# A change to a kernel

A Trainium2 kernel in raw Bass. Each change is traced through the code before it is run; then its result is given, and at the end why.

## The inputs

From the reference program:

~~~python
D_MODEL = 1024
BATCH = 1
SEQ = 256
DEPTH = 2
HEAD_DIM = 64
BLOCK_Q = 128
ROPE_THETA = 10000.0
RMS_EPS = 1e-6
NEG_INF = -1e30
D_FF = 2816
NSA_HEADS = 8
NSA_KV_HEADS = 2
CMP_BLOCK = 32
CMP_STRIDE = 16
CMP_HIDDEN = 256
SLC_BLOCK = 64
N_SELECT = 16
NSA_WINDOW = 512
FORCE_SCORE = 1e9
SWA_HEADS = 8
SWA_KV_HEADS = 2
SWA_WINDOW = 128
FOX_HEADS = 8
MLA_HEADS = 8
MLA_Q_RANK = 256
MLA_KV_RANK = 128
MLA_NOPE_DIM = 64
MLA_ROPE_DIM = 32
MLA_V_DIM = 64
NSA_Q_COLS = NSA_HEADS * HEAD_DIM
NSA_KV_COLS = NSA_KV_HEADS * HEAD_DIM
NSA_GATE_COLS = 3 * NSA_HEADS
SWA_Q_COLS = SWA_HEADS * HEAD_DIM
SWA_KV_COLS = SWA_KV_HEADS * HEAD_DIM
EVEN_SPLITS = (NSA_Q_COLS,) + (NSA_KV_COLS,) * 6 + (NSA_GATE_COLS, SWA_Q_COLS, SWA_KV_COLS, SWA_KV_COLS)
EVEN_IN_COLS = sum(EVEN_SPLITS)
EVEN_OUT_COLS = NSA_Q_COLS + SWA_Q_COLS
FOX_COLS = FOX_HEADS * HEAD_DIM
ODD_SPLITS = (FOX_COLS, FOX_COLS, FOX_COLS, FOX_HEADS, MLA_Q_RANK, MLA_KV_RANK, MLA_ROPE_DIM)
~~~

The reference program's inputs, by name, type and shape:

~~~text
x: float32 [1, 256, 1024]
l0_ffn1_norm: float32 [1024]
l0_ffn1_w_gate: float32 [1024, 2816]
l0_ffn1_w_up: float32 [1024, 2816]
l0_ffn1_w_down: float32 [2816, 1024]
l0_mix_norm: float32 [1024]
l0_w_in: float32 [1024, 2072]
l0_nsa_gate_b: float32 [24]
l0_nsa_q_norm: float32 [64]
l0_nsa_kc_norm: float32 [64]
l0_nsa_ks_norm: float32 [64]
l0_nsa_kw_norm: float32 [64]
l0_cmp_pos_k: float32 [32, 64]
l0_cmp_pos_v: float32 [32, 64]
l0_cmpk_w1: float32 [2048, 256]
l0_cmpk_w2: float32 [256, 64]
l0_cmpv_w1: float32 [2048, 256]
l0_cmpv_w2: float32 [256, 64]
l0_swa_q_norm: float32 [64]
l0_swa_k_norm: float32 [64]
l0_swa_sinks: float32 [8]
l0_w_out: float32 [1024, 1024]
l0_ffn2_norm: float32 [1024]
l0_ffn2_w_gate: float32 [1024, 2816]
l0_ffn2_w_up: float32 [1024, 2816]
l0_ffn2_w_down: float32 [2816, 1024]
l1_ffn1_norm: float32 [1024]
l1_ffn1_w_gate: float32 [1024, 2816]
l1_ffn1_w_up: float32 [1024, 2816]
l1_ffn1_w_down: float32 [2816, 1024]
l1_mix_norm: float32 [1024]
l1_w_in: float32 [1024, 1960]
l1_fox_f_bias: float32 [8]
l1_fox_q_norm: float32 [64]
l1_fox_k_norm: float32 [64]
l1_mla_q_a_norm: float32 [256]
l1_mla_w_q_b: float32 [256, 768]
l1_mla_kv_a_norm: float32 [128]
l1_mla_w_kv_b: float32 [128, 1024]
l1_mla_q_norm: float32 [96]
l1_mla_k_norm: float32 [96]
l1_w_out: float32 [1024, 1024]
l1_ffn2_norm: float32 [1024]
l1_ffn2_w_gate: float32 [1024, 2816]
l1_ffn2_w_up: float32 [1024, 2816]
l1_ffn2_w_down: float32 [2816, 1024]
~~~

## The kernel

This version passes the check below. Parts that the changes do not touch are left out, as marked.

~~~python
from contextlib import ExitStack
import numpy as np
import concourse.bass as bass
from concourse import mybir
F32 = mybir.dt.float32
F32R = mybir.dt.float32r
BF16 = mybir.dt.bfloat16
ALU = mybir.AluOpType
ACT = mybir.ActivationFunctionType
AX = mybir.AxisListType
P = 128
SEQ = 256
NT = SEQ // P
D = 1024
DC = D // P
FF = 2816
STEP = 256
NSTEP = FF // STEP
HD = 64
EPS = 1e-6
BIG = 1e30
NCMP = 15
CMPH = 256
CB, CS = 32, 16
UNIT = 2048
RAW, SPLIT = 3, 6
LEAD = 4
FFN_UNITS = 3 * NSTEP
# ... lines 29 to 32 left out
NPROJ = len(M0_PROJ)
M0_OUT = NPROJ + 4
M0_UNITS = M0_OUT + 4
M1_OUT = len(M1_PROJ) + 2
M1_UNITS = M1_OUT + 4
# ... lines 38 to 41 left out
U_M0 = FFN_UNITS
U_M1 = 3 * FFN_UNITS + M0_UNITS
# ... lines 44 to 48 left out
T_BANK = (4, 4, 0, 4, 4, 0)
# ... lines 50 to 60 left out
COLS = {}
# ... lines 62 to 66 left out
    _at += _w
COLS_W = _at
# ... lines 69 to 75 stand in the diff
OUT_OF = {2: 0, 3: 1, 4: 2, 5: 3, 6: 4, 7: 5, 8: 6, 9: 7}
M0_CHAINS = [(1, 0, 4, 0, None), (2, 1, 4, 0, None), (8, 1, 2, 1, 0), (9, 2, 2, 2, 1), (10, 3, 4, 3, None), (11, 0, 4, 3, None), (12, 1, 2, 4, 2)]
M0_TJOBS = [(0, "rot"), (0, "gain"), (1, "rot"), (1, "gain"), (2, "rot"), (3, "rot"), (4, "rot"), (5, "rot"), (6, "rot")]
M1_CHAINS = [("cq", 0, 1), ("ckv", 0, 1), ("q", 0, 2), ("mq", 0, 3), ("mq", 1, 3), ("q", 1, 4), ("mk", 0, 5), ("k", 0, 6), ("mk", 1, 5), ("k", 1, 7)]
def trunk(nc, A, out):
    ctx = ExitStack()
    with ctx:
        def sem(name):
            return ctx.enter_context(nc.semaphore(name))
# ... lines 85 to 88 left out
        def at(name, shape, dt=F32, offset=None):
            size = int(np.prod(shape[1:])) * (2 if dt == BF16 else 4)
# ... lines 91 to 95 left out
        raw = [at(f"raw{i}", [P, UNIT]) for i in range(RAW)]
        w_at = place[0]
        w_hi = [at(f"w_hi{i}", [P, UNIT], F32R) for i in range(SPLIT)]
        w_lo = [at(f"w_lo{i}", [P, UNIT], F32R) for i in range(SPLIT)]
# ... lines 100 to 209 left out
        par_loaded = sem("par_loaded")
        rows_loaded = sem("rows_loaded")
# ... lines 212 to 217 stand in the diff
        rstd_ready = sem("rstd_ready")
        xn_ready = sem("xn_ready")
# ... lines 220 to 223 left out
        mul_done = sem("mul_done")
# ... lines 225 to 301 left out
            return j // JOBS, int(b > 0), slice(0, 4) if b == 0 else slice(b - 1, 4, 2)
        def of_heads(sl, g):
# ... lines 304 to 309 stand in the diff
            hi, lo = (oA_hi, oA_lo) if e < 6 else (oB_hi, oB_lo)
            c = 2 * (e % 2)
# ... lines 312 to 315 left out
        downs = [A[n + "w_down"].rearrange("(c p) n -> p c n", p=P) for n, _ in ffn_names]
        def down_index(j):
            return 3 * j + 4 if j < NSTEP - 1 else 3 * NSTEP - 1
        def heads4(ap, h, w):
            return ap.rearrange("p t (h d) -> p t h d", d=w)[:, :, 0:h, :]
        @block.sync
        def _(sp):
# ... lines 323 to 345 stand in the diff
            def mixer(u0, w_in, spans, others, w_out, order):
                w = w_in.rearrange("(k p) n -> p k n", p=P)
                parts = [(w[:, :, c:c + n], n) for c, n in spans]
# ... lines 349 to 351 left out
                parts += [(wo[:, 2 * e:2 * e + 2, :], D) for e in order]
                for n, (src, inner) in enumerate(parts):
                    u = u0 + n
                    load(u, slot(u, src.shape[1] * inner, inner), src).then_inc(raw_loaded[u % RAW], 16)
            ffn(0)
            w1k, w1v = (A[n].rearrange("(c p) n -> p c n", p=P) for n in ("l0_cmpk_w1", "l0_cmpv_w1"))
            mixer(U_M0, A["l0_w_in"], M0_COLS,
# ... lines 359 to 367 left out
            for i, (t, c0, c1) in enumerate(X_PARTS):
                sp.wait_ge(x_updated, 5 * N_PARTS + i + 1)
                sp.dma_start(ov[:, t, c0:c1], x[:, t, c0:c1]).then_inc(out_stored, 16)
            sp.wait_ge(out_stored, 16 * N_PARTS)
        @block.gpsimd
        def _(pool):
            steps = [0]
            def link(ins):
                steps[0] += 1
                ins.then_inc(g_step, 1)
                pool.wait_ge(g_step, steps[0])
            def norm(m):
                for t in range(NT):
# ... lines 381 to 383 left out
                    else:
                        pool.wait_ge(sq_done, N_PARTS * m + 3)
                        link(nc.gpsimd.tensor_tensor(ms[:, m, 1:2], ms[:, m, 1:2], ms[:, m, 2:3], ALU.add))
                        total = ms[:, m, 1:2]
# ... lines 388 to 393 stand in the diff
            def mixer0():
                for n, (u, bank, h, rope, value) in enumerate(M0_CHAINS):
# ... lines 396 to 398 left out
                    src = nat[n % 2][:, :, 0:w]
# ... lines 400 to 402 left out
                    nc.gpsimd.tensor_tensor(t2[:, :, 0:w], src, src, ALU.mult).then_inc(hsq_done, 1)
# ... lines 404 to 406 left out
                    for half in range(2):
# ... lines 408 to 417 left out
            def mixer1():
                c0 = len(M0_CHAINS)
                m = 0
                for n, (what, part, _) in enumerate(M1_CHAINS):
                    width, cnt = {"cq": (256, 2), "ckv": (P, 2), "q": (HD, 8), "k": (HD, 8), "mq": (96, 8), "mk": (96, 8)}[what]
                    pool.wait_ge(hss_done, c0 + n + 1)
                    inverse_rms(srs[:, n % 4, :], ssq2[:, n % 4, :], ssq[:, n % 4, :], width, cnt, hrs_ready)
                    if what in ("mq", "mk"):
                        m += 1
                        pool.wait_ge(hn_ready, c0 + m)
# ... lines 428 to 430 left out
                        for half in range(2):
                            a, b = (16 * half, 16 - 16 * half)
# ... lines 433 to 436 left out
            pool.wait_ge(pool_const, 1)
# ... lines 438 to 465 stand in the diff
                ins.then_inc(a_step, 1)
                act.wait_ge(a_step, steps[0])
            def norm(m):
                for i, (t, c0, c1) in enumerate(X_PARTS):
# ... lines 470 to 472 left out
                        act.wait_ge(x_updated, N_PARTS * (m - 1) + i + 1)
# ... lines 474 to 480 stand in the diff
                        act.wait_ge(xT_ready, 4 * m + c // 2 + 1)
                    src = ps[:, T_BANK[m] + c // 2, (c % 2) * SEQ:(c % 2 + 1) * SEQ]
                    nc.scalar.activation(h_hi[:, c, :], src, ACT.Copy, scale=gain_col(m, c)).then_inc(hhi_ready, 1)
            def ffn(f, last):
                u0 = U_FFN[f]
                def step(j, js):
# ... lines 487 to 495 stand in the diff
                    up = u0 + (3 * js + 1 if js else 2)
                    done = 11 * f + js + 1
                    if not isinstance(j, int):
                        up, done = 6 * j + up, 2 * j + done
                    act.wait_ge(unit_done, up)
                    nc.scalar.activation(sg[:, :].rearrange("p (b n) -> p b n", b=2), ps[:, bank:bank + 2, 0:SEQ],
                                         ACT.Silu).then_inc(silu_done, 1)
                    act.wait_ge(mul_done, done)
                    nc.scalar.activation(a_hi[:, js % 2, :, :].rearrange("p b n -> p (b n)"), act_v[:, :],
                                         ACT.Copy).then_inc(ahi_ready, 1)
                    next_split(2)
                step(0, 0)
                n_loop = (NSTEP - 1) // 2 - (1 if last else 0)
                with act.Fori(0, n_loop) as i:
# ... lines 510 to 528 left out
            def att_evac(j):
# ... lines 530 to 532 left out
                nc.scalar.activation(pT[j % PT_RING][:, :], ps[:, 6 + j % T_RING, :], ACT.Copy).then_inc(pT_ready, 1)
            def att_out(j):
                e = ends_output(j)
# ... lines 536 to 549 stand in the diff
                    if j + 3 < j1:
                        att_exp(j + 3)
                att_out(j1 - 1)
            def copy_T(job_bank, dst):
                nc.scalar.activation(dst, ps[:, job_bank, :], ACT.Copy).then_inc(hT_ready, 1)
            def mixer0():
                u0 = U_M0
# ... lines 557 to 561 left out
                def rows_out(n):
                    u, bank, h, rope, value = M0_CHAINS[n]
                    act.wait_ge(unit_done, u0 + u + 1)
                    src = ps[:, bank, :].rearrange("p (t n) -> p t n", t=NT)
# ... lines 566 to 571 left out
                def w_split(n):
                    if n in M0_EXACT:
                        copy_half(u0 + n)
                    else:
                        split_list(u0, M0_SIZES, n)
# ... lines 577 to 581 left out
                act.wait_ge(unit_done, u0 + 4)
                nc.scalar.activation(gateT[:, :], ps[0:24, 0, 0:SEQ], ACT.Copy).then_inc(gateT_ready, 1)
# ... lines 584 to 593 left out
                act.wait_ge(unit_done, u0 + 8)
# ... lines 595 to 598 left out
                nc.scalar.activation(kcv[:, :], ps[0:NCMP, 4, 0:256], ACT.Copy).then_inc(kcv_ready, 1)
# ... lines 600 to 602 left out
                nc.scalar.activation(kcT[:, :, 0:NCMP], ps[:, 7, 0:32].rearrange("p (g c) -> p g c", g=2)[:, :, 0:NCMP],
                                     ACT.Copy).then_inc(kcT_ready, 1)
# ... lines 605 to 615 left out
                for b in range(4):
                    act.wait_ge(pcT_done, b + 1)
# ... lines 618 to 625 stand in the diff
                o0 = len(M0_TJOBS)
                c0 = len(M0_CHAINS)
                free = [0]
                def rows_out(n):
                    what, part, u = M1_CHAINS[n]
                    act.wait_ge(unit_done, u0 + u + 1)
                    if what in ("mq", "mk"):
                        z = natm[part]
                        if what == "mk":
                            act.wait_ge(mT_done, part + 1)
                            kv = ps[:, 4 + 2 * part:6 + 2 * part, :].rearrange("p t (h d) -> p t h d", d=P)
                            for t in range(NT):
                                nc.scalar.activation(heads4(z[:, :, :], 4, 96)[:, t, :, 0:HD], kv[:, t, :, 0:HD], ACT.Copy)
                                nc.scalar.activation(heads4(z[:, :, :], 4, 96)[:, t, :, HD:96], kr[:, t, None, :].to_broadcast([P, 4, 32]), ACT.Copy)
                                ins = nc.scalar.activation(vm[:, t, 4 * part:4 * part + 4, :], kv[:, t, :, HD:P], ACT.Copy)
                            link(ins)
                            src = z[:, :, :]
                        else:
                            src = ps[:, 4 + 2 * part:6 + 2 * part, 0:384]
                            nc.scalar.activation(z[:, :, :], src, ACT.Copy)
                        act.wait_ge(hss_done, c0 + n)
                        nc.scalar.activation(sq1[:, :, :], src, ACT.Square).then_inc(hsq_done, 1)
                        return
                    b = M1_PROJ.index(u) % 2
                    if what == "cq":
                        src = ps[:, 1, :].rearrange("p (t n) -> p t n", t=NT)[:, :, 88:96]
                        nc.scalar.activation(nat1[3][:, :, 248:256], src, ACT.Copy)
                        nc.scalar.activation(sq1[:, :, 248:256], src, ACT.Square).then_inc(hsq_done, 1)
# ... lines 654 to 656 left out
                    src = ps[:, b, :].rearrange("p (t n) -> p t n", t=NT)
                    dst = nat1[{"cq": 3, "ckv": 2, "q": part, "k": 2 + part}[what]]
# ... lines 659 to 663 left out
                    nc.scalar.activation(dst[:, :, 0:w], src[:, :, at_:at_ + w], ACT.Copy).then_inc(bank_free, 1)
                    act.wait_ge(bank_free, free[0])
                    act.wait_ge(hss_done, c0 + n)
                    nc.scalar.activation(sq1[:, :, 0:w], dst[:, :, 0:w], ACT.Square).then_inc(hsq_done, 1)
                def values_out(u):
                    act.wait_ge(unit_done, u0 + u + 1)
# ... lines 670 to 682 left out
                def m_evac(n):
                    act.wait_ge(mT_done, n + 1)
                    dst = (qmT if n < 2 else kmT)[:, 4 * (n % 2):4 * (n % 2) + 4, :]
                    nc.scalar.activation(dst.rearrange("p (b h) t -> p b (h t)", b=2), ps[0:96, 2:4, :], ACT.Copy).then_inc(mT_ready, 1)
                def w_split(n):
                    split_list(u0, M1_SIZES, n)
                w_split(4)
                act.wait_ge(unit_done, u0 + 1)
                src = ps[:, 0, :].rearrange("p (t n) -> p t n", t=NT)
                nc.scalar.activation(nat1[3][:, :, 0:248], src[:, :, 8:256], ACT.Copy)
                nc.scalar.activation(f_raw[:, :, :], src[:, :, 0:8], ACT.Copy)
                nc.scalar.activation(sq1[:, :, 0:248], src[:, :, 8:256], ACT.Square).then_inc(nat_ready, 1)
# ... lines 695 to 719 left out
                values_out(9)
                for j in range(4):
# ... lines 722 to 729 stand in the diff
            norm(0)
# ... lines 731 to 737 stand in the diff
            nc.scalar.activation(mask1[:, P:2 * P], tab[:, T_CAUSAL:T_CAUSAL + P], ACT.Copy)
            nc.scalar.activation(mask1w[:, P:2 * P], tab[:, T_CAUSAL:T_CAUSAL + P], ACT.Copy)
            nc.scalar.activation(mask1w[:, 0:P], tab[:, T_BAND:T_BAND + P], ACT.Copy).then_inc(cast_ready, 1)
# ... lines 741 to 752 left out
        def _(dve):
            steps = [0]
            def link(ins):
# ... lines 756 to 773 stand in the diff
            def norm(m):
                for c in range(DC):
                    dve.wait_ge(hhi_ready, DC * m + 2 * (c // 2) + 2)
                    src = ps[:, T_BANK[m] + c // 2, (c % 2) * SEQ:(c % 2 + 1) * SEQ]
                    nc.vector.scalar_tensor_tensor(out=h_lo[:, c, :], in0=src, scalar=gain_col(m, c), in1=h_hi[:, c, :].bitcast(F32),
                                                   op0=ALU.mult, op1=ALU.subtract).then_inc(hlo_ready, 1)
            def add_to_x(m, bank, scale, last_unit):
                for i, (t, c0, c1) in enumerate(X_PARTS):
                    if i < N_PARTS - 1:
                        dve.wait_ge(acc_ready, (N_PARTS - 1) * m + i + 1)
                    else:
                        dve.wait_ge(unit_done, last_unit + 1)
                    b0, b1 = bank + 2 * t + c0 // 512, bank + 2 * t + c1 // 512
                    nc.vector.scalar_tensor_tensor(out=x[:, t, c0:c1], in0=ps[:, b0:b1, :].rearrange("p b n -> p (b n)"), scalar=scale,
                                                   in1=x[:, t, c0:c1], op0=ALU.mult, op1=ALU.add).then_inc(x_updated, 1)
                    if m < 5 and c1 == D:
                        norm_rows(m + 1, t)
            def ffn(f, last):
                u0 = U_FFN[f]
                def step(j, js):
                    loop = not isinstance(j, int)
# ... lines 795 to 803 stand in the diff
                    done = 11 * f + js + 1
                    if loop:
                        done = 2 * j + done
                    if loop or done > 1:
                        dve.wait_ge(alo_ready, done - 1)
                    dve.wait_ge(silu_done, done)
                    nc.vector.tensor_tensor(act_v[:, :].rearrange("p (b n) -> p b n", b=2), sg[:, :].rearrange("p (b n) -> p b n", b=2),
                                            ps[:, bank:bank + 2, SEQ:2 * SEQ], ALU.mult).then_inc(mul_done, 1)
                    dve.wait_ge(ahi_ready, done)
                    nc.vector.tensor_tensor(a_lo[:, js % 2, :, :].rearrange("p b n -> p (b n)"), act_v[:, :],
                                            a_hi[:, js % 2, :, :].rearrange("p b n -> p (b n)").bitcast(F32),
                                            ALU.subtract).then_inc(alo_ready, 1)
# ... lines 816 to 846 left out
            def att_scale(j):
# ... lines 848 to 853 left out
                if kind == SWA:
                    dve.wait_ge(esink_ready, j - 4 * JOBS + 1)
                    link(nc.vector.tensor_tensor(den2[:, s, 0:n], den[:, s, 0:n], esink[:, s, 0:n], ALU.add))
                    d = den2
                link(nc.vector.reciprocal(rden[:, s, 0:n], d[:, s, 0:n]))
                r = rden
                if kind in (SLC, WIN):
                    gv = gate[:, :].rearrange("p (t h b) -> p t h b", t=NT, b=3)[:, qt, of_heads(hs, g), 1 if kind == SLC else 2]
                    link(nc.vector.tensor_tensor(gden[:, s, 0:n], rden[:, s, 0:n], gv, ALU.mult))
# ... lines 863 to 865 left out
            def att_out(j):
                e = ends_output(j)
                if e is not None:
                    dve.wait_ge(ohi_ready, e + 1)
# ... lines 870 to 886 stand in the diff
            def mixer0():
                u0 = U_M0
                dve.wait_ge(rows_loaded, 32)
                link(nc.vector.tensor_scalar(row("l0_nsa_q_norm"), row("l0_nsa_q_norm"), 0.125, None, ALU.mult))
# ... lines 891 to 898 left out
                link(nc.vector.tensor_scalar(nsink[:, :], row("l0_swa_sinks"), -1.0, None, ALU.mult))
                def build_flat():
                    dve.wait_ge(unit_done, u0 + 1)
                    for m, name in enumerate(("l0_cmp_pos_k", "l0_cmp_pos_v")):
                        c0 = COLS[name][0]
                        for g in range(2):
                            tok = ps[g * HD:(g + 1) * HD, 4, m * SEQ:(m + 1) * SEQ].rearrange("p (b j) -> p j b", j=CS)
                            for jj in range(2):
                                for b0 in range(2):
                                    src = tok[:, jj:CS:2, b0:b0 + NCMP]
# ... lines 909 to 912 left out
                def chain(n):
# ... lines 914 to 925 left out
                    dst = heads4(t1[n % 2][:, :, :], h, HD)
# ... lines 927 to 971 left out
                def w_split(n):
                    if n in M0_EXACT:
                        copy_half(u0 + n)
                    else:
                        split_list(u0, M0_SIZES, n)
# ... lines 977 to 990 left out
                link(nc.vector.tensor_scalar(gden1[:, :], gden1[:, :], 1.0, None, ALU.add))
                link(nc.vector.reciprocal(gate[:, :], gden1[:, :]))
# ... lines 993 to 999 left out
                compressed_probabilities()
# ... lines 1001 to 1008 stand in the diff
                u0 = U_M1
                c0 = len(M0_CHAINS)
# ... lines 1011 to 1018 left out
                link(ins)
# ... lines 1020 to 1022 left out
                def sums(n):
                    what, part, _ = M1_CHAINS[n]
                    dve.wait_ge(hsq_done, c0 + n + 1)
                    if what in ("cq", "ckv"):
                        w = 256 if what == "cq" else P
                        dst, src = ssq[:, n % 4, 0:NT], sq1[:, :, 0:w]
                    else:
                        w = 96 if what in ("mq", "mk") else HD
                        dst, src = ssq[:, n % 4, :].rearrange("p (t h) -> p t h", t=NT), heads4(sq1[:, :, 0:4 * w], 4, w)
                    nc.vector.tensor_reduce(dst, src, AX.X, ALU.add).then_inc(hss_done, 1)
                def scaled(n):
                    what, part, _ = M1_CHAINS[n]
                    dve.wait_ge(hrs_ready, c0 + n + 1)
# ... lines 1036 to 1050 left out
                def rotated(n, m):
                    what, part, _ = M1_CHAINS[n]
                    z = heads4(natm[part][:, :, :], 4, 96)
                    dve.wait_ge(hn_ready, c0 + m + 1)
                    dve.wait_ge(rot2_ready, c0 + m + 1)
# ... lines 1056 to 1069 left out
                def w_split(n):
                    split_list(u0, M1_SIZES, n)
                w_split(4)
                dve.wait_ge(nat_ready, c0 + 1)
# ... lines 1074 to 1078 left out
                nc.vector.scalar_tensor_tensor(out=lf[:, :, :].rearrange("p t h -> p (t h)"), in0=fz[:, :], scalar=0.0, in1=fl[:, :],
                                               op0=ALU.min, op1=ALU.subtract).then_inc(lf_ready, 1)
# ... lines 1081 to 1108 left out
                sums(9)
                scaled(9)
# ... lines 1111 to 1128 stand in the diff
            norm(2)
            ffn(1, False)
# ... lines 1131 to 1137 left out
        def _(pe):
            def passes(dst, lhs, rhs, start, stop):
                nc.tensor.matmul(dst, lhs[0], rhs[0], start=start, stop=False)
                nc.tensor.matmul(dst, lhs[0], rhs[1], start=False, stop=False)
# ... lines 1142 to 1153 left out
            def down_tile(us, lhs, bank, t, start=False, stop=False):
                w = wslot(us, UNIT, D)
                for half in range(2):
                    for c in range(2):
                        ins = passes(ps[:, bank + 2 * t + half, :], tuple(v[:, c, t * P:(t + 1) * P] for v in lhs),
                                     tuple(v[:, c, half * 512:(half + 1) * 512] for v in w),
                                     start and c == 0, stop and c == 1)
                    if stop and (t, half) in ((0, 1), (1, 0)):
                        ins.then_inc(acc_ready, 1)
                return ins
            def down(us, lhs, bank, start=False):
# ... lines 1165 to 1173 stand in the diff
                down_tile(us + 1, lhs_b, bank, 1, stop=True).then_inc(unit_done, 1)
            def ffn(f):
                u0 = U_FFN[f]
                m = NORM_FFN[f]
                def gate_up(j, js):
                    bank = 4 + 2 * (js % 2)
                    u = u0 + (3 * js - 1 if js else 0)
                    loop = not isinstance(j, int)
                    if loop:
                        pe.wait_ge(mul_done, 2 * j + max(NSTEP * f + js - 1, 1))
                    elif js:
# ... lines 1185 to 1191 stand in the diff
                                if js == 0 and n == 0:
                                    pe.wait_ge(hlo_ready, DC * m + max(k + 1, 2 * b + 2))
                                ins = passes(ps[:, bank + b, n * SEQ:(n + 1) * SEQ], tuple(v[:, k, b * P:(b + 1) * P] for v in w),
                                             (h_hi[:, k, :], h_lo[:, k, :]), k == 0, k == DC - 1)
                        ins.then_inc(unit_done, 1)
                def activations(js):
                    return a_hi[:, js % 2, :, :], a_lo[:, js % 2, :, :]
# ... lines 1199 to 1205 stand in the diff
                for b in range(4):
                    nc.tensor.matmul(ps[:, b, :], zero_b[:, :], zero_b[:, 0:1].to_broadcast([P, 512]), start=True, stop=False)
                with pe.Fori(0, (NSTEP - 3) // 2) as i:
                    for half in range(2):
                        gate_up(i, 1 + half)
                        down_step(i, half)
                gate_up(NSTEP - 2, NSTEP - 2)
                down_step(NSTEP - 3, NSTEP - 3)
                gate_up(NSTEP - 1, NSTEP - 1)
                pe.wait_ge(alo_ready, NSTEP * f + NSTEP - 1)
                down_last(u0 + down_index(NSTEP - 2), activations(NSTEP - 2), activations(NSTEP - 1), 0,
                          lambda: pe.wait_ge(alo_ready, NSTEP * (f + 1)))
# ... lines 1218 to 1235 left out
            def att_head(j, i, n, end):
# ... lines 1237 to 1240 left out
                dst = ps[:, 2 + j % QK_RING, n * keys:(n + 1) * keys]
# ... lines 1242 to 1289 left out
            def attention(a0, a1, before_loop=None):
                j0, j1 = JOBS * a0, JOBS * a1
                for j in range(j0, j0 + 3):
                    att_qk(j)
                    att_qk_odd(j)
                if before_loop:
                    before_loop()
                for j in range(j0, j1):
                    if j + 3 < j1:
                        att_qk(j + 3)
                    att_pT(j)
                    if j + 3 < j1:
                        att_qk_odd(j + 3)
                    if j > j0:
                        att_pv(j - 1)
# ... lines 1305 to 1311 stand in the diff
                        between()
                    for k in range(DC):
                        if us == U_M1 and t == 0:
                            pe.wait_ge(hlo_ready, DC * NORM_M1 + k + 1)
                        ins = passes(ps[:, bank, t * 256:t * 256 + width], tuple(v[:, k, t * P:(t + 1) * P] for v in (h_hi, h_lo)),
                                     tuple(v[:, k, :] for v in w), k == 0, k == DC - 1)
                ins.then_inc(unit_done, 1)
# ... lines 1319 to 1325 stand in the diff
                down_last(u0 + first + 2, parts(2), parts(3), 4, lambda: None)
            def mixer0():
                u0 = U_M0
                def tjob(j):
# ... lines 1330 to 1333 left out
                    src = t1[n % 2] if what == "rot" and M0_CHAINS[n][2] == 4 else qg
                    for c in range(2):
                        for t in range(NT):
                            ins = nc.tensor.transpose(ps[:, 5 + j % 2, c * SEQ + t * P:c * SEQ + (t + 1) * P],
                                                      src[:, t, c * P:(c + 1) * P], ident)
                    ins.then_inc(hT_done, 1)
                def proj(u):
# ... lines 1341 to 1348 left out
                    bank = [c[1] for c in M0_CHAINS if c[0] == u][0]
                    project(u0, u, M0_COLS[M0_PROJ.index(u)][1], bank)
# ... lines 1351 to 1357 stand in the diff
                            ins = nc.tensor.matmul(ps[:, 2 + half, m * 32:m * 32 + 30], w[c // 4][:, c % 4, half * P:(half + 1) * P],
# ... lines 1359 to 1365 stand in the diff
                        pe.wait_ge(hlo_ready, DC * NORM_M0 + max(k + 1, 2))
                        ins = passes(ps[:, 4, m * SEQ:(m + 1) * SEQ], tuple(v[:, k, m * P:(m + 1) * P] for v in w),
                                     (h_hi[:, k, :], h_lo[:, k, :]), k == 0, k == DC - 1)
                ins.then_inc(unit_done, 1)
# ... lines 1370 to 1376 stand in the diff
                ins.then_inc(unit_done, 1)
# ... lines 1378 to 1439 left out
            def mixer1():
                u0 = U_M1
                c0 = len(M0_CHAINS)
                o0 = len(M0_TJOBS)
                def proj(u, between=None):
                    i = M1_PROJ.index(u)
                    if u == 2:
                        pe.wait_ge(nat_ready, c0 + 1)
# ... lines 1448 to 1450 left out
                def c_T(n):
                    pe.wait_ge(rot_ready, c0 + n + 1)
# ... lines 1453 to 1466 left out
                proj(1)
                proj(2)
# ... lines 1469 to 1475 stand in the diff
                        for c in range(2):
                            ins = passes(ps[:, 4 + 2 * half + t, 0:384], tuple(v[:, c, t * P:(t + 1) * P] for v in (cq_hi, cq_lo)),
                                         tuple(v[:, c, half * 384:(half + 1) * 384] for v in w), c == 0, c == 1)
                ins.then_inc(unit_done, 1)
# ... lines 1480 to 1486 stand in the diff
                        ins = passes(ps[:, 4 + 2 * half + t, :], (ckv_hi[:, t * P:(t + 1) * P], ckv_lo[:, t * P:(t + 1) * P]),
                                     tuple(v[:, 0, half * 512:(half + 1) * 512] for v in w), True, True)
                ins.then_inc(unit_done, 1)
# ... lines 1490 to 1493 left out
                for j in range(4):
                    pe.wait_ge(rot_ready, c0 + 2 + j + 1)
                    if j == 2:
                        pe.wait_ge(nat_ready, c0 + 3)
# ... lines 1498 to 1505 left out
                pe.wait_ge(nat_ready, c0 + 2)
# ... lines 1507 to 1551 left out
def kernel(**inputs):
# ... lines 1553 to 1561 left out
    A = {}
    for name, a in arrays.items():
        A[name] = nc.dram_tensor(name, a.shape, mybir.dt.from_np(a.dtype), kind="ExternalInput").ap()
# ... lines 1565 to 1568 left out
~~~

## The check

Each version is built for the chip and then run in the instruction-level simulator with its race detector on. The run must end, and the outputs must be finite and agree with the reference within bounds. A version can fail by a data race, a semaphore race, a deadlock, NaN or inf, wrong values, a read of memory that it has not written, or a refusal by the build. The simulator fills memory that was never written with NaN and refuses most reads of bytes that still belong to an earlier tile.

## Change 1, to the kernel above

~~~diff
--- before.py
+++ after.py
@@ -69,7 +69,8 @@
 A_M0, A_M1, A_END = 0, 6, 10
 SLC, WIN, SWA, FOX, MLA = range(5)
 ATT = [(SLC, 0), (SLC, 1), (WIN, 0), (WIN, 1), (SWA, 0), (SWA, 1), (MLA, 0), (MLA, 1), (FOX, 0), (FOX, 1)]
-SPLIT_EVERY = 2
+M0_POOL, M1_POOL = 3, 3
+POOL_UNITS = [*range(U_M0 + M0_OUT, U_M0 + M0_OUT + M0_POOL), *range(U_M1 + M1_OUT, U_M1 + M1_OUT + M1_POOL)]
 FOX_T_BANK = (6, 7, 1, 3)
 JOBS = 3
 QK_RING, T_RING, PT_RING = 4, 2, 5
@@ -212,6 +213,7 @@
         raw_loaded = [sem(f"raw_loaded{i}") for i in range(RAW)]
         hi_ready = sem("hi_ready")
         lo_ready = sem("lo_ready")
+        pool_split = sem("pool_split")
         unit_done = sem("unit_done")
         x_updated = sem("x_updated")
         sq_done = sem("sq_done")
@@ -304,6 +306,13 @@
             return slice(4 * g + sl.start, 4 * g + 4, sl.step or 1)
         def ends_output(j):
             return OUT_OF.get(j // JOBS) if j % JOBS == JOBS - 1 else None
+        def before(u):
+            return u - sum(p < u for p in POOL_UNITS)
+        def wait_unit(engine, u, more=0):
+            if u in POOL_UNITS:
+                engine.wait_ge(pool_split, POOL_UNITS.index(u) + 1)
+            else:
+                engine.wait_ge(lo_ready, more + (before(u) + 1))
         def o_parts(e):
             if e < 4:
                 return h_hi[:, 2 * e:2 * e + 2, :], h_lo[:, 2 * e:2 * e + 2, :]
@@ -323,23 +332,23 @@
             xv = A["x"][0, :, :].rearrange("(t p) d -> p t d", p=P)
             for t in range(NT):
                 sp.dma_start(x[:, t, :], xv[:, t, :]).then_inc(x_loaded[t], 16)
-            def load(u, dst, src):
-                if not isinstance(u, int) or u >= RAW:
-                    sp.wait_ge(lo_ready, u - (RAW - 1))
+            def load(u, dst, src, more=0):
+                if u >= RAW:
+                    wait_unit(sp, u - RAW, more)
                 return sp.dma_start(dst, src)
             def slot(u_static, size, inner):
                 return raw[u_static % RAW][:, 0:size].rearrange("p (a b) -> p a b", b=inner)
             def ffn(f):
                 u0 = U_FFN[f]
-                def gate_up(u, us, c0):
+                def gate_up(us, c0, more=0):
                     for n, w in enumerate((gates[f], ups[f])):
-                        load(u + n, slot(us + n, UNIT, STEP), w[:, :, bass.ds(c0, STEP)]).then_inc(raw_loaded[(us + n) % RAW], 16)
-                gate_up(u0, u0, 0)
+                        load(us + n, slot(us + n, UNIT, STEP), w[:, :, bass.ds(c0, STEP)], more).then_inc(raw_loaded[(us + n) % RAW], 16)
+                gate_up(u0, 0)
                 with sp.Fori(0, (NSTEP - 1) // 2) as i:
                     for half in range(2):
                         us = u0 + 2 + 3 * half
-                        gate_up(6 * i + us, us, (2 * i + 1 + half) * STEP)
-                        load(6 * i + (us + 2), slot(us + 2, UNIT, D), downs[f][:, bass.ds((2 * i + half) * 2, 2), :])\
+                        gate_up(us, (2 * i + 1 + half) * STEP, 6 * i)
+                        load(us + 2, slot(us + 2, UNIT, D), downs[f][:, bass.ds((2 * i + half) * 2, 2), :], 6 * i)\
                             .then_inc(raw_loaded[(us + 2) % RAW], 16)
                 u = u0 + FFN_UNITS - 1
                 load(u, slot(u, UNIT, D), downs[f][:, 2 * NSTEP - 2:2 * NSTEP, :]).then_inc(raw_loaded[u % RAW], 16)
@@ -388,6 +397,13 @@
                     link(nc.gpsimd.tensor_scalar(ms_eps[:, m, t:t + 1], total, 1.0, EPS, ALU.mult, ALU.add))
                     nc.gpsimd.tensor_tensor(rstd[:, m, t:t + 1], ms_eps[:, m, t:t + 1], mhalf[:, 0:1], ALU.pow)\
                         .then_inc(rstd_ready, 1)
+            def split(u):
+                s = u % RAW
+                pool.wait_ge(raw_loaded[s], 16 * (u // RAW) + 16)
+                pool.wait_ge(unit_done, u - (SPLIT - 1))
+                link(nc.gpsimd.tensor_copy(w_hi[u % SPLIT][:, :], raw[s][:, :]))
+                nc.gpsimd.tensor_tensor(w_lo[u % SPLIT][:, :], raw[s][:, :], w_hi[u % SPLIT][:, :].bitcast(F32), ALU.subtract)\
+                    .then_inc(pool_split, 1)
             def inverse_rms(dst, tmp, src, width, n, signal, parts=P):
                 link(nc.gpsimd.tensor_scalar(tmp[0:parts, 0:n], src[0:parts, 0:n], 1.0 / width, EPS, ALU.mult, ALU.add))
                 nc.gpsimd.tensor_tensor(dst[0:parts, 0:n], tmp[0:parts, 0:n], mhalf[0:parts, 0:n], ALU.pow).then_inc(signal, 1)
@@ -438,28 +454,32 @@
             norm(0)
             norm(1)
             mixer0()
+            for n in range(M0_OUT, M0_OUT + M0_POOL):
+                split(U_M0 + n)
             norm(2)
             norm(3)
             norm(4)
             mixer1()
+            for n in range(M1_OUT, M1_OUT + M1_POOL):
+                split(U_M1 + n)
             norm(5)
         @block.scalar
         def _(act):
-            def split(u, us, size=UNIT, i=0):
-                s = us % RAW
+            def split(u, size=UNIT, i=0):
+                s = u % RAW
                 act.wait_ge(raw_loaded[s], 32 * i + (16 * ((u - s) // RAW) + 16))
                 if u >= SPLIT:
                     act.wait_ge(unit_done, 6 * i + (u - (SPLIT - 1)))
-                nc.scalar.activation(w_hi[us % SPLIT][:, 0:size], raw[s][:, 0:size], ACT.Copy).then_inc(hi_ready, 1)
+                nc.scalar.activation(w_hi[u % SPLIT][:, 0:size], raw[s][:, 0:size], ACT.Copy).then_inc(hi_ready, 1)
             def copy_half(u):
                 act.wait_ge(raw_loaded[u % RAW], 16 * (u // RAW) + 16)
                 act.wait_ge(unit_done, u - (SPLIT - 1))
                 nc.scalar.activation(w_half0[u % SPLIT][:, :], raw[u % RAW][:, 0:UNIT // 2], ACT.Copy).then_inc(hi_ready, 1)
             def split_list(u0, sizes, n):
                 if n < len(sizes):
-                    split(u0 + n, u0 + n, sizes[n])
+                    split(u0 + n, sizes[n])
                 elif u0 + n < U_END:
-                    split(u0 + n, u0 + n)
+                    split(u0 + n)
             steps = [0]
             def link(ins):
                 steps[0] += 1
@@ -474,7 +494,7 @@
                     nc.scalar.activation(xn[:, t, c0:c1], x[:, t, c0:c1], ACT.Square, scale=D ** -0.5,
                                          accum_out=ms[:, m, i:i + 1]).then_inc(sq_done, 1)
                 if m == 0:
-                    split(0, 0)
+                    split(0)
                     act.wait_ge(par_loaded, 16)
                 for c in range(DC):
                     if c % 2 == 0:
@@ -487,9 +507,9 @@
                     def next_split(n):
                         us = u0 + 3 * js + 4 + n
                         if not isinstance(j, int):
-                            split(us, us, i=j)
+                            split(us, i=j)
                         elif us < U_END:
-                            split(us, us)
+                            split(us)
                     next_split(0)
                     next_split(1)
                     bank = 4 + 2 * (js % 2)
@@ -536,14 +556,11 @@
                 if e is not None:
                     act.wait_ge(pv_done, j + 1)
                     nc.scalar.activation(o_parts(e)[0].rearrange("p c t -> p (c t)"), ps[:, e % 2, :], ACT.Copy).then_inc(ohi_ready, 1)
-            def attention(a0, a1, w_split, units):
+            def attention(a0, a1):
                 j0, j1 = JOBS * a0, JOBS * a1
-                units = list(units)
                 for j in range(j0, j0 + 3):
                     att_exp(j)
                 for j in range(j0, j1):
-                    if units and (j - j0) % SPLIT_EVERY == 1:
-                        w_split(units.pop(0))
                     att_evac(j)
                     if j > j0:
                         att_out(j - 1)
@@ -618,8 +635,8 @@
                     nc.scalar.activation(pcT[:, 2 * b:2 * b + 2, :].rearrange("p h t -> p (h t)"), ps[0:NCMP, (4, 7)[b % 2], :], ACT.Copy)\
                         .then_inc(pcT_ready, 1)
                 t_evac(8)
-                attention(A_M0, A_M1, w_split, range(M0_OUT, M0_OUT + LEAD + 1))
-                for n in range(M0_OUT + LEAD + 1, M0_UNITS + LEAD):
+                attention(A_M0, A_M1)
+                for n in range(M0_OUT + M0_POOL, M0_UNITS + LEAD):
                     w_split(n)
             def mixer1():
                 u0 = U_M1
@@ -722,8 +739,8 @@
                     act.wait_ge(hT_done, o0 + j + 1)
                     dst = (qfT[:, 0:2, :], qfT[:, 2:4, :], kfT[:, 0:2, :], kfT[:, 2:4, :])[j]
                     copy_T(FOX_T_BANK[j], dst.rearrange("p c t -> p (c t)"))
-                attention(A_M1, A_END, w_split, range(M1_OUT, M1_OUT + LEAD + 1))
-                for n in range(M1_OUT + LEAD + 1, M1_UNITS + LEAD):
+                attention(A_M1, A_END)
+                for n in range(M1_OUT + M1_POOL, M1_UNITS + LEAD):
                     w_split(n)
             act.dma_start(ident, A["shape_tables"][:, T_ID:T_ID + P]).then_inc(ident_loaded, 16)
             act.dma_start(par[:, :], A["columns"]).then_inc(par_loaded, 16)
@@ -731,7 +748,7 @@
             act.dma_start(rows[:, :], A["rows"].partition_broadcast(P)).then_inc(rows_loaded, 16)
             act.dma_start(tab[:, P:T_COLS], A["shape_tables"][:, P:T_COLS]).then_inc(rows_loaded, 16)
             for n in range(1, LEAD):
-                split(n, n)
+                split(n)
             act.wait_ge(rows_loaded, 32)
             nc.scalar.activation(id_b[:, :], ident, ACT.Copy)
             nc.scalar.activation(mask0[:, :], tab[:, T_CAUSAL:T_CAUSAL + P], ACT.Copy)
@@ -756,18 +773,18 @@
                 steps[0] += 1
                 ins.then_inc(v_step, 1)
                 dve.wait_ge(v_step, steps[0])
-            def split(u, us, size=UNIT):
-                dve.wait_ge(hi_ready, u + 1)
+            def split(us, size=UNIT, more=0):
+                dve.wait_ge(hi_ready, more + (before(us) + 1))
                 nc.vector.tensor_tensor(w_lo[us % SPLIT][:, 0:size], raw[us % RAW][:, 0:size],
                                         w_hi[us % SPLIT][:, 0:size].bitcast(F32), ALU.subtract).then_inc(lo_ready, 1)
             def copy_half(u):
-                dve.wait_ge(hi_ready, u + 1)
+                dve.wait_ge(hi_ready, before(u) + 1)
                 nc.vector.tensor_copy(w_half1[u % SPLIT][:, :], raw[u % RAW][:, UNIT // 2:UNIT]).then_inc(lo_ready, 1)
             def split_list(u0, sizes, n):
                 if n < len(sizes):
-                    split(u0 + n, u0 + n, sizes[n])
+                    split(u0 + n, sizes[n])
                 elif u0 + n < U_END:
-                    split(u0 + n, u0 + n)
+                    split(u0 + n)
             def norm_rows(m, t):
                 dve.wait_ge(rstd_ready, NT * m + t + 1)
                 nc.vector.tensor_scalar(xn[:, t, :], x[:, t, :], rstd[:, m, t:t + 1], None, ALU.mult).then_inc(xn_ready, 1)
@@ -795,9 +812,9 @@
                     def next_split(n):
                         us = u0 + 3 * js + 4 + n
                         if loop:
-                            split(6 * j + us, us)
+                            split(us, more=6 * j)
                         elif us < U_END:
-                            split(us, us)
+                            split(us)
                     next_split(0)
                     next_split(1)
                     bank = 4 + 2 * (js % 2)
@@ -870,17 +887,14 @@
                     hi, lo = o_parts(e)
                     nc.vector.tensor_tensor(lo.rearrange("p c t -> p (c t)"), ps[:, e % 2, :],
                                             hi.rearrange("p c t -> p (c t)").bitcast(F32), ALU.subtract).then_inc(olo_ready, 1)
-            def attention(a0, a1, w_split, units):
+            def attention(a0, a1):
                 j0, j1 = JOBS * a0, JOBS * a1
-                units = list(units)
                 for j in range(j0, j0 + 3):
                     att_max(j)
                 for j in range(j0, j1):
                     att_scale(j)
                     if j + 3 < j1:
                         att_max(j + 3)
-                    if units and (j - j0) % SPLIT_EVERY == 1:
-                        w_split(units.pop(0))
                     if j > j0:
                         att_out(j - 1)
                 att_out(j1 - 1)
@@ -1001,8 +1015,8 @@
                 chain(4)
                 chain(5)
                 chain(6)
-                attention(A_M0, A_M1, w_split, range(M0_OUT, M0_OUT + LEAD + 1))
-                for n in range(M0_OUT + LEAD + 1, M0_UNITS + LEAD):
+                attention(A_M0, A_M1)
+                for n in range(M0_OUT + M0_POOL, M0_UNITS + LEAD):
                     w_split(n)
                 add_to_x(NORM_M0, 4, 1.0, u0 + M0_UNITS - 1)
             def mixer1():
@@ -1111,18 +1125,18 @@
                 dve.wait_ge(dt_done, 1)
                 nc.vector.tensor_scalar(negDT[:, :], ps[0:8, 0, 0:SEQ], -1.0, None, ALU.mult)
                 nc.vector.tensor_copy(dnat[:, :, :].rearrange("p t h -> p (t h)"), ps[:, 0, SEQ:SEQ + 16]).then_inc(dt_ready, 1)
-                attention(A_M1, A_END, w_split, range(M1_OUT, M1_OUT + LEAD + 1))
-                for n in range(M1_OUT + LEAD + 1, M1_UNITS + LEAD):
+                attention(A_M1, A_END)
+                for n in range(M1_OUT + M1_POOL, M1_UNITS + LEAD):
                     w_split(n)
                 add_to_x(NORM_M1, 4, 1.0, u0 + M1_UNITS - 1)
             nc.vector.memset(zero_b[:, :], 0.0)
             nc.vector.memset(mask1[:, 0:P], 0.0).then_inc(const_ready, 1)
             for t in range(NT):
                 norm_rows(0, t)
-            split(0, 0)
+            split(0)
             norm(0)
             for n in range(1, LEAD):
-                split(n, n)
+                split(n)
             ffn(0, False)
             norm(1)
             mixer0()
@@ -1165,9 +1179,9 @@
                 down_tile(us, lhs, bank, 0, start)
                 down_tile(us, lhs, bank, 1, start).then_inc(unit_done, 1)
             def down_last(us, lhs_a, lhs_b, bank, before_b):
-                pe.wait_ge(lo_ready, us + 1)
+                wait_unit(pe, us)
                 down_tile(us, lhs_a, bank, 0)
-                pe.wait_ge(lo_ready, us + 2)
+                wait_unit(pe, us + 1)
                 before_b()
                 down_tile(us + 1, lhs_b, bank, 0, stop=True)
                 down_tile(us, lhs_a, bank, 1).then_inc(unit_done, 1)
@@ -1185,7 +1199,7 @@
                         pe.wait_ge(mul_done, NSTEP * f + js - 1)
                     for n in range(2):
                         us = u + n
-                        pe.wait_ge(lo_ready, (6 * j if loop else 0) + us + 1)
+                        wait_unit(pe, us, 6 * j if loop else 0)
                         w = wslot(us, UNIT, STEP)
                         for b in range(2):
                             for k in range(DC):
@@ -1199,7 +1213,7 @@
                 def down_step(j, js):
                     us = u0 + down_index(js)
                     loop = not isinstance(j, int)
-                    pe.wait_ge(lo_ready, (6 * j if loop else 0) + us + 1)
+                    wait_unit(pe, us, 6 * j if loop else 0)
                     pe.wait_ge(alo_ready, (2 * j if loop else 0) + (NSTEP * f + js + 1))
                     down(us, activations(js), 0)
                 gate_up(0, 0)
@@ -1305,7 +1319,7 @@
                 att_pv(j1 - 1)
             def project(u0, n, width, bank, between=None):
                 us = u0 + n
-                pe.wait_ge(lo_ready, us + 1)
+                wait_unit(pe, us)
                 w = wslot(us, DC * width, width)
                 for t in range(NT):
                     if t and between:
@@ -1319,7 +1333,7 @@
             def out_proj(u0, first, e0, parts):
                 for e in range(2):
                     us = u0 + first + e
-                    pe.wait_ge(lo_ready, us + 1)
+                    wait_unit(pe, us)
                     pe.wait_ge(olo_ready, e0 + e + 1)
                     down(us, parts(e), 4, start=e == 0)
                 pe.wait_ge(olo_ready, e0 + 4)
@@ -1351,7 +1365,7 @@
                 def hidden(u):
                     m, n = divmod(u - 4, 2)
                     pe.wait_ge(flat_built, 1)
-                    pe.wait_ge(lo_ready, u0 + u + 1)
+                    wait_unit(pe, u0 + u)
                     w = tuple(v[(u0 + u) % SPLIT][:, :].rearrange("p (c n) -> p c n", n=CMPH) for v in (w_half0, w_half1))
                     for half in range(2):
                         for c in range(8):
@@ -1359,7 +1373,7 @@
                                                    flat[:, m, 8 * n + c, :], start=n == 0 and c == 0, stop=n == 1 and c == 7)
                     ins.then_inc(unit_done, 1)
                 pe.wait_ge(cast_ready, 1)
-                pe.wait_ge(lo_ready, u0 + 1)
+                wait_unit(pe, u0 + 0)
                 w = wslot(u0, UNIT, 256)
                 for m in range(2):
                     for k in range(DC):
@@ -1370,7 +1384,7 @@
                 proj(1)
                 proj(2)
                 pe.wait_ge(nat_ready, 1)
-                pe.wait_ge(lo_ready, u0 + 4)
+                wait_unit(pe, u0 + 3)
                 w = wslot(u0 + 3, DC * P, P)
                 for k in range(DC):
                     ins = passes(ps[:, 0, 0:SEQ], tuple(v[:, k, :] for v in w), (h_hi[:, k, :], h_lo[:, k, :]), k == 0, k == DC - 1)
@@ -1469,7 +1483,7 @@
                 c_T(0)
                 c_T(1)
                 pe.wait_ge(clo_ready, 1)
-                pe.wait_ge(lo_ready, u0 + 4)
+                wait_unit(pe, u0 + 3)
                 w = wslot(u0 + 3, 1536, 768)
                 for half in range(2):
                     for t in range(NT):
@@ -1480,7 +1494,7 @@
                 proj(4)
                 pe.wait_ge(clo_ready, 2)
                 pe.wait_ge(hsq_done, c0 + 5)
-                pe.wait_ge(lo_ready, u0 + 6)
+                wait_unit(pe, u0 + 5)
                 w = wslot(u0 + 5, 1024, 1024)
                 for half in range(2):
                     for t in range(NT):
~~~

### Trace

1. The diff, hunk by hunk.
   - Constants: `SPLIT_EVERY` goes; `M0_POOL, M1_POOL = 3, 3` and `POOL_UNITS` arrive.
   - New semaphore `pool_split`.
   - `before(u)` and `wait_unit(engine, u, more)` are added, choosing `pool_split` or `lo_ready`.
   - SP: `load` takes a static `u` plus `more`. Its guard becomes `if u >= RAW`. `gate_up` and the down load pass `6 * i` as `more`. Buffers `raw[0..2]`, semaphores `raw_loaded`.
   - Pool: `split(u)` writes `w_hi`/`w_lo` from `raw`, and is called after `mixer0` and `mixer1`.
   - ACT: `split` loses `us`; the `w_split` calls leave `attention`, and the tail loops start at `M0_OUT + M0_POOL` and `M1_OUT + M1_POOL`.
   - DVE: `attention` and the tail loops change the same way, `split` loses `u` and gains `more`, and the `hi_ready` waits now count with `before`.
   - PE: every `lo_ready` wait becomes `wait_unit`.

2. Unit numbers. FFN_UNITS = 33, so U_M0 = 33. The printed users of mixer 0 cover units 0 to 12, which puts M0_OUT at 13, M0_UNITS at 17 and U_M1 at 99 + 17 = 116. Mixer 1 has units 0 to 9, so M1_OUT = 10. The list lines are left out, but these values fit the printed indices. POOL_UNITS = 46, 47, 48, 126, 127, 128.

3. Pool `split(46)`. It waits for `raw_loaded[1]` at 16*15+16 = 256, the sixteenth load of that slot (units 1, 4, ..., 46). It also waits `unit_done >= 41`, which covers unit 40, the previous owner of split slot 4. The copy is followed by `link`, which waits for its completion on `g_step`, so the Trainium skill's warning in the GPSIMD reference, that Pool order is no barrier between cores, is met. The subtraction then signals `pool_split`. Both instructions have SBUF operands only. Units 47 and 48 use slots 5 and 0 with waits 42 and 43. This closes.

4. Counts after the pool units. `before(49)` = 46, so the DVE waits `hi_ready >= 47`. ACT has by then split 0..45 and 49, which is 47 increments. PE's `wait_unit(pe, 49)` wants `lo_ready >= 47`, which is the same count. For unit 50 both give 48. For 126 the pool value is 4, and `before(129)` + 1 = 124 = 130 - 6. The counts are right.

5. Could the pool work deadlock? Unit 49's load waits `pool_split >= 1`. Pool reaches `split(46)` after its `mixer0`, whose chains need units up to 12 only. `split(48)` needs unit 42 done, which lies before the output projection. ACT's `split(49)` needs `unit_done >= 44`, and its `split(52)` needs 47, given by `down` for unit 46, which rests on `pool_split` and `olo_ready`. No cycle appears.

6. Do the splits removed from attention take a needed order with them? ACT lost `unit_done` waits up to 50 - 5 = 45, but `rows_out` for unit 12 has already waited `u0 + 12 + 1` = 46. In mixer 1 `values_out(9)` waits `u0 + 10` = 126, above the lost 131 - 5 = 126 or equal to it. The DVE's lost `hi_ready` waits sat at only five of the iterations, so they could not guard a ring over all the jobs. The waits in the left-out attention lines cannot be inspected.

7. SP's wait in the FFN loops for f >= 1. For f = 1, u0 = 50: load 50 waits for unit 47 (`pool_split >= 2`), and 51 for unit 48 (`pool_split >= 3`). In the loop us = 52 gives `wait_unit(sp, 49, 6 * i)`, which is `lo_ready >= 6i + 47`. Unit 49 is not in the pool list, so the rolled form is right on every trip. For f = 3, u0 = 130, us = 132 gives unit 129 and `6i + 124`, also right.

8. SP's wait in the FFN loop for f = 0, u0 = 0. The old guard was `if not isinstance(u, int) or u >= RAW`, with u = 6*i + 2 a loop expression, so a wait for `6i + 2 - 2` = 6i was emitted. The new guard is `if u >= RAW` with the static value. In half 0, `us = u0 + 2 + 3 * half` = 2, and `gate_up` calls `load(2, ..., more=6*i)`. Is a wait emitted? 2 >= 3 is false, so Python emits none, and the instruction lies inside the rolled `sp.Fori(0, (NSTEP - 1) // 2)`, which makes five trips. The load of unit 6i + 2 has no wait on any trip.
   - Trip i = 0: unit 2 into `raw[2]`, first use, harmless. Unit 3 waits `lo_ready >= 1`, unit 4 waits 2, unit 5 waits 3, unit 6 waits 4, unit 7 waits 5.
   - Trip i = 1: unit 8 into `raw[2]`, no wait. `raw[2]` holds unit 5. The strongest thing SP knows is `lo_ready >= 5`, units 0 to 4 split. Release of unit 5 needs `lo_ready >= 6`.
   - Middle trip i = 2: unit 14 follows the wait of unit 13, which is 6 + 5 = 11, while unit 11 needs 12.
   - Last trip i = 4: unit 26 follows 18 + 5 = 23, while unit 23 needs 24.

9. Does something else order unit 8's DMA behind unit 5's readers? The readers are ACT's `nc.scalar.activation(w_hi[...], raw[s][:, 0:size], ACT.Copy)` and the DVE's subtraction from `raw[us % RAW]`. ACT waits for `raw_loaded[2] >= 32` before unit 5, which orders it after DMA 5 only. SP executes no other wait between units 7 and 8. So the write of `raw[2]` for unit 8 is unordered with both reads of unit 5.
   It is unordered with the DMA of unit 5 as well. SP never waited for that DMA, and the Trainium skill's DMA page says that two DMAs on one queue are not ordered and that only the completion semaphore orders them. The missing step is always exactly one split, so the overlap is also likely in time: as soon as unit 4's low part is finished, units 7 and 8 are both issued.

10. A side effect on `raw_loaded[2]`: the increments of DMAs 5 and 8 can mix, so ACT's wait for 32 might be met by a blend of both. That is the shared-semaphore hazard the same page describes, a semaphore race from the same missing wait. If unit 8's bytes replaced unit 5's early, the FFN weights would also be wrong.

11. Remaining places. The prefetch before the loop, `gate_up(u0, 0)`, loads units 0 and 1 with no wait, rightly. Half 1 has us = 5, 6, 7, all >= 3. The load of unit 32 waits for unit 29, `lo_ready >= 30`. PE's rolled waits take `6 * j` plus a static unit, with no such threshold. ACT's `if u >= SPLIT` in `split` sees us = u0 + 3*js + 4 + n, at least 7 with js = 1 in the loop, so its wait is kept.

12. Weighing. The pool splits and the renumbered counts hold on the printed lines. The certain fault is the dropped wait on the first load of each FFN 0 loop trip, met at trip 1, long before any pool unit. It gives unordered accesses to `raw[2]`: DMA against the ACT and DVE reads, and DMA against DMA. The mixed `raw_loaded[2]` increments rank second and wrong values third. The forecast is a data race on `raw[2]`.

Verdict before the run: it fails with a data race (chance of passing: 4 in 100).

### Result

The version failed with a data race.

~~~text
RaceCondition: Single-core race (core 0)
WRITE(raw2_51) without proper synchronization with prior op READ(raw2_51) which is DVE instruction #18, but this WRITE is only synchronized with DVE instructions through #17. The current op is SDMA packets on HWDGE queue of SP (qSPDynamicHW) engines 0,1,2,3,4,5,6,7,8,9,10,11,12,13,14,15 (#10 on engine 0).
Prior Instruction I-1675 : DVE TensorTensor wait:S[hi_ready]>=6 out=[dt.float32r@w_lo5_63_set:[[2048, 128], [1, 2048]]] in=[dt.float32@raw2_51_set:[[2048, 128], [1, 2048]], dt.float32@w_hi5_57_set:[[2048, 128], [1, 2048]]] op=AluOpType.subtract  update:S[lo_ready]++1
Current Instruction I-202 :  SP DMACopy out=[dt.float32@raw2_51_set:[[2048, 128], [256, 8], [1, 256]], R64[SP_bcreg0_lo:SP_bcreg0_hi]] in=[dt.float32@l0_ffn1_w_gate_set:R[SP_tmp_200][[2816, 128], [360448, 8], [1, 256]], R64[SP_bcreg0_lo:SP_bcreg0_hi]] queue=qSPDynamicHW mode=Copy oob_is_err=True cce_op=AluOpType.bypass single_packet=False ant_dge_precooked=True  update:S[raw_loaded2]+=16
~~~

## Trying a fix

Step 8 found it. The prior op, DVE #18 waiting `S[hi_ready]>=6`, is unit 5's subtraction; the SP gate load into `raw2` is unit 8, synchronized only through #17. `if u >= RAW` drops the wait; the repair must emit `6 * i` whenever `more` is a loop expression.

~~~diff
--- before.py
+++ after.py
@@ -334,5 +334,5 @@
                 sp.dma_start(x[:, t, :], xv[:, t, :]).then_inc(x_loaded[t], 16)
             def load(u, dst, src, more=0):
-                if u >= RAW:
+                if not isinstance(more, int) or u >= RAW:
                     wait_unit(sp, u - RAW, more)
                 return sp.dma_start(dst, src)
~~~

For `us` = 2 the call is `wait_unit(sp, -1, 6 * i)`. Since -1 is not in `POOL_UNITS` and `before(-1) + 1` is 0, it waits for `lo_ready >= 6 * i`: 0 on the first trip, 6 before unit 8 and 24 before unit 26. Prologue loads stay unguarded, and other guards are unchanged. The remaining risk is a second fault in the Pool splits, whose semaphore counts and slot owners agree on the printed lines but whose surroundings are partly left out. Chance of passing: 88 in 100.

The patched version passed the check.

The pass confirms that the restored wait closes the race. The patched version was not run on a chip. The patch cures the fault: each looped load of `raw[2]` now waits for the split of the unit it replaces. The wait for 0 on the first trip adds no order, and nothing of the change is given up. The similar guard `if u >= SPLIT` in ACT's `split` needs no mending: in the loop its static `us` is at least 7.

## Why change 1 failed

The rule that decides the case comes from the code and the message: a slot that is read by compute on another engine, as `raw` is by ACT and the DVE, may be overwritten only behind a wait that covers its last reader. Before the change, `not isinstance(u, int) or` made every load with a loop expression wait, whatever its static part.

A chip would be exposed too: no semaphore holds the DMA behind the readers, and early bytes would corrupt weights (not run).

The trace in hindsight. The forecast was right. Step 8 decided it by evaluating "2 >= 3 is false" inside the rolled loop, and step 9 found that nothing else orders the reads.

Step 6 is false in "the lost 131 - 5 = 126": the last unit dropped from mixer 1's attention is 116 + 10 + 4 = 130, so the lost wait is 130 - 5 = 125, below the 126 that `values_out(9)` waits for. Its conclusion stands.

Steps 2, 5 and 6 rest partly on left-out lines; step 9's "likely in time" is a guess. The patched version keeps the Pool splits and the renumbered counts, and its pass supports the conclusions of steps 3 to 7. The mixed `raw_loaded[2]` increments of step 10 were not reported; the repaired wait removes them as well.

To carry over. When a loop expression in a helper is split into a static part and an offset, re-evaluate each Python `if` on the static part alone: Python decides it once, while the kernel is built, so a guard that is false for the static part removes the wait from every trip of a rolled loop, also from trips that need it.
